# Transformer block with stick-breaking attention, gated linear attention and gated feed-forward

A Trainium2 kernel in Tile, and a series of changes to it. Each change is traced through the code, then its result is given.

The kernel normalises 16 meta tokens and 512 sequence tokens into `hnh` and `hnl`, a high and a low float32r part laid out with features on the partitions and 528 tokens along the free dimension. `proj` multiplies split weights by split activations in three matmul terms, with two token segments placed either side of a PSUM bank boundary. Four gated-linear-attention heads and four stick-breaking head pairs follow, and their gated outputs are mixed, normalised, passed through a convolutional gated feed-forward stage and added to the residual. Tiles come from SBUF pools on two sides and from two PSUM pools of two and four slots, and slots are reused by tag. The data dependencies of each tile order the engines, and `issue_after` adds a few ordering edges, each within one queue.

## The inputs

The reference program's inputs, by name, type and shape:

~~~text
x: float32 [1, 512, 1024]
meta_tokens: float32 [16, 1024]
norm_mix_pre: float32 [1, 1024]
w_in: float32 [1, 1024, 6672]
w_gk_up: float32 [1, 16, 512]
b_gk: float32 [1, 512]
gla_head_norm: float32 [1, 256]
w_sb_out: float32 [1, 512, 1024]
w_gla_out: float32 [1, 1024, 1024]
w_o: float32 [1, 1024, 1024]
norm_mix_post: float32 [1, 1024]
norm_ffn_pre: float32 [1, 1024]
w_ffn_up: float32 [1, 1024, 2816]
w_ffn_gate: float32 [1, 1024, 2816]
conv_w: float32 [1, 3, 2816]
conv_b: float32 [1, 2816]
w_ffn_down: float32 [1, 2816, 1024]
norm_ffn_post: float32 [1, 1024]
~~~

## The kernel

This version passes the check below.

~~~python
import math
from contextlib import ExitStack
import concourse.bass as bass
import concourse.tile as tile
from concourse import mybir
from concourse.masks import make_identity
from concourse._compat import with_exitstack
F32 = mybir.dt.float32
F32R = mybir.dt.float32r
I32 = mybir.dt.int32
AF = mybir.ActivationFunctionType
ALU = mybir.AluOpType
PSUM = bass.MemoryType.PSUM
P = 128
D = 1024
KT = D // P
NM = 16
SEQ = 512
T = NM + SEQ
SPLIT = 272
T0 = 14
TQ = T - T0
ALL = ((0, SPLIT), (SPLIT, T))
LATE = ((T0, SPLIT), (SPLIT, T))
OUTS = ((0, SPLIT - T0), (SPLIT - T0, TQ))
FFNS = ((0, 256), (256, TQ))
SBH, SBD = 8, 64
GH, GK, GV = 4, 128, 256
RANK = 16
FF = 2816
FT = FF // P
EPS = 1e-6
SET_LN_EXP = 6
C_SBQ, C_SBK, C_SBV = 0, 512, 1024
C_GQ, C_GK, C_GV, C_GR, C_LR = 1536, 2048, 2560, 3584, 4608
C_MSB, C_MGLA = 4624, 5648
CHUNKS = [(0, 128), (128, 128), (256, 128), (384, 128), (512, 16)]
LEVELS = (64, 32, 16, 8, 4, 2, 1)
@with_exitstack
def block_kernel(ctx: ExitStack, tc: tile.TileContext, x, meta_tokens, norm_mix_pre, w_in, w_gk_up, b_gk,
                 gla_head_norm, w_sb_out, w_gla_out, w_o, norm_mix_post, norm_ffn_pre, w_ffn_up,
                 w_ffn_gate, conv_w, conv_b, w_ffn_down, norm_ffn_post, out):
    nc = tc.nc
    pe, act, dve, pool, sp = nc.tensor, nc.scalar, nc.vector, nc.gpsimd, nc.sync
    x = x[0]
    out = out[0]
    w_in, w_gk_up, w_sb_out, w_gla_out, w_o = w_in[0], w_gk_up[0], w_sb_out[0], w_gla_out[0], w_o[0]
    w_up, w_gate, w_down = w_ffn_up[0], w_ffn_gate[0], w_ffn_down[0]
    conv_w = conv_w[0]
    psm = ctx.enter_context(tc.tile_pool(name="psm", bufs=2, space=PSUM))
    pss = ctx.enter_context(tc.tile_pool(name="pss", bufs=4, space=PSUM))
    cst = ctx.enter_context(tc.tile_pool(name="cst", bufs=1))
    wp = ctx.enter_context(tc.tile_pool(name="wp", bufs=3))
    def mmt(name):
        return psm.tile([P, 1024], F32, tag="mm", name=name)
    def pst(name):
        return pss.tile([P, 512], F32, tag="s", name=name)
    def f32(ap):
        return ap.bitcast(F32)
    def load_w(src, nk, name, hi_out=None, lo_out=None, lo_eng=pool):
        ncol = src.shape[-1]
        raw = wp.tile([P, nk, ncol], F32, tag="raw", name=f"raw_{name}")
        sp.dma_start(raw, src)
        if hi_out is None:
            hi_out = wp.tile([P, nk, ncol], F32R, tag="wh", name=f"wh_{name}", bufs=2)
            lo_out = wp.tile([P, nk, ncol], F32R, tag="wl", name=f"wl_{name}", bufs=2)
        act.copy(hi_out, raw)
        lo_eng.tensor_tensor(out=lo_out, in0=raw, in1=f32(hi_out), op=ALU.subtract)
        return hi_out, lo_out
    def cols(w, c0, n=P):
        return w[:, c0 : c0 + n].rearrange("(k p) m -> p k m", p=P)
    def proj(w, xh, xl, segs, name, apart=False):
        wh, wl = w
        nk, m = wh.shape[1], wh.shape[2]
        (l0, l1), (_, l2) = segs
        pt = mmt(f"pt_{name}")
        segs = [(pt[:m, 512 - l1 + l0 : 512], l0, l1), (pt[:m, 512 : 512 + l2 - l1], l1, l2)]
        steps = [(k, a, b) for k in range(nk) for a, b in ((wh, xh), (wh, xl), (wl, xh))]
        for grp in ([[s] for s in segs] if apart else [segs]):
            for n, (k, a, b) in enumerate(steps):
                for dst, lo, hi in grp:
                    pe.matmul(dst, a[:, k, :], b[:, k, lo:hi], start=n == 0, stop=n == len(steps) - 1)
        return pt[:m, 512 - l1 + l0 : 512 + l2 - l1]
    def rstd_of(pl, ss, n, name):
        shp = list(ss.shape)
        r0 = pl.tile(shp, F32, tag="rs_r", name=f"r0_{name}")
        act.activation(r0, ss, AF.Ln, scale=1.0 / n, bias=epst[: shp[0]])
        act.activation(r0, r0, AF.Exp, scale=-0.5)
        v = pl.tile(shp, F32, tag="rs_v", name=f"v_{name}")
        dve.tensor_scalar(out=v, in0=ss, scalar1=-0.5 / n, scalar2=-0.5 * EPS, op0=ALU.mult, op1=ALU.add)
        a = pl.tile(shp, F32, tag="rs_a", name=f"a_{name}")
        dve.tensor_tensor(out=a, in0=r0, in1=r0, op=ALU.mult)
        dve.tensor_tensor(out=a, in0=a, in1=v, op=ALU.mult)
        dve.scalar_tensor_tensor(out=a, in0=a, scalar=1.5, in1=r0, op0=ALU.add, op1=ALU.mult)
        return a
    def split(hi, lo, src):
        act.copy(hi, src)
        dve.tensor_tensor(out=lo, in0=src, in1=f32(hi), op=ALU.subtract)
    def split_v(hi, lo, src):
        dve.tensor_copy(hi, src)
        dve.tensor_tensor(out=lo, in0=src, in1=f32(hi), op=ALU.subtract)
    def tables(n):
        return act.add_instruction(mybir.InstLoadActFuncSet(
            act_func_set_id=n, name=nc.get_next_instruction_name(), engine=mybir.EngineType.Activation, ins=[], outs=[]))
    def sigmoid(pl, x, m, nm, bufs=1):
        e = pl.tile(list(x.shape), F32, tag="lse", name=f"lse{nm}", bufs=bufs)
        act.activation(e, x, AF.Abs)
        if m is not None:
            dve.tensor_scalar(out=m, in0=x, scalar1=0.0, scalar2=None, op0=ALU.min)
        act.activation(e, e, AF.Exp, scale=-1.0)
        act.activation(e, e, AF.Ln, bias=1.0)
        if m is not None:
            dve.tensor_tensor(out=e, in0=m, in1=e, op=ALU.subtract)
        else:
            dve.scalar_tensor_tensor(out=e, in0=x, scalar=0.0, in1=e, op0=ALU.min, op1=ALU.subtract)
        act.activation(e, e, AF.Exp)
        return e
    epst = cst.tile([P, 1], F32, name="epst")
    dve.memset(epst, EPS)
    tables(SET_LN_EXP)
    ident = cst.tile([P, P], F32, name="ident")
    make_identity(nc, ident)
    tri = cst.tile([P, P], F32R, name="tri")
    neg1 = cst.tile([P, P], F32R, name="neg1")
    ucum = cst.tile([P, P], F32, name="ucum")
    tmpc = cst.tile([P, P], F32, name="tmpc")
    pool.memset(tmpc, -1.0)
    pool.tensor_copy(neg1, tmpc)
    pool.affine_select(out=tmpc, in_=tmpc, compare_op=ALU.is_ge, fill=0.0, base=0, pattern=[[-1, P]], channel_multiplier=1)
    pool.tensor_copy(tri, tmpc)
    pool.memset(ucum, 1.0 / 16.0)
    pool.affine_select(out=ucum, in_=ucum, compare_op=ALU.is_ge, fill=0.0, base=0, pattern=[[1, P]], channel_multiplier=-1)
    g3bc = cst.tile([P, D], F32, name="g3bc")
    ghbc = cst.tile([P, GV], F32, name="ghbc")
    cw = cst.tile([P, 4, FT], F32, name="cw")
    p1 = ExitStack()
    ph = p1.enter_context(tc.tile_pool(name="ph", bufs=1))
    hnh = ph.tile([P, KT, T], F32R, name="hnh")
    hnl = ph.tile([P, KT, T], F32R, name="hnl")
    with tc.tile_pool(name="p0", bufs=2, side="right") as p0:
        g0bc = p0.tile([P, D], F32, name="g0bc", bufs=1)
        order = (1, 2, 0, 3, 4)
        xts = {}
        for i in order:
            rows = P if i else NM
            xts[i] = p0.tile([P, D], F32, name=f"xt{i}", bufs=1)
            sp.dma_start(xts[i][:rows], x[(i - 1) * P : i * P, :] if i else meta_tokens)
            if i == 1:
                sp.dma_start(g0bc, norm_mix_pre[0].partition_broadcast(P))
        for i in order:
            rows = P if i else NM
            t_lo = NM + (i - 1) * P if i else 0
            xt = xts[i]
            junk = p0.tile([P, D], F32, tag="junk", name=f"junk{i}", bufs=1)
            ss = p0.tile([P, 1], F32, tag="ss", name=f"ss{i}")
            act.activation(junk[:rows], xt[:rows], AF.Square, accum_out=ss[:rows])
            r = rstd_of(p0, ss[:rows], D, f"in{i}")
            xs = p0.tile([P, D], F32, tag="xs", name=f"xs{i}", bufs=3)
            if i == 0:
                act.mul(xs[:rows], xt[:rows], r)
                last_xs = pool.tensor_tensor(out=xs[:rows], in0=xs[:rows], in1=g0bc[:rows], op=ALU.mult)
            else:
                xs_dve = dve.scalar_tensor_tensor(out=xs[:rows], in0=xt[:rows], scalar=r, in1=g0bc[:rows], op0=ALU.mult, op1=ALU.mult)
            for b in range(2):
                tp = pst(f"tp{i}_{b}")
                tv = tp.rearrange("p (k t) -> p k t", k=4)[:, :, :rows]
                for k in range(4):
                    c = (4 * b + k) * P
                    pe.transpose(tv[:, k, :], xs[:rows, c : c + P], ident[:rows, :rows])
                split(hnh[:, 4 * b : 4 * b + 4, t_lo : t_lo + rows], hnl[:, 4 * b : 4 * b + 4, t_lo : t_lo + rows], tv)
    p2 = ExitStack()
    po_ = p2.enter_context(tc.tile_pool(name="po_", bufs=1, side="right"))
    oh = po_.tile([P, 8, TQ], F32R, name="oh")
    ol = po_.tile([P, 8, TQ], F32R, name="ol")
    act.dma_start(ghbc, gla_head_norm[0].partition_broadcast(P))
    with ExitStack() as pgs:
        pgc = pgs.enter_context(tc.tile_pool(name="pgc", bufs=1))
        mk = {}
        mkd = pgc.tile([P, T], F32, name="mkd")
        with tc.issue_after(last_xs.ins):
            for h in LEVELS:
                m = pgc.tile([P, 264], F32, name=f"mk{h}")
                pool.memset(m, 1.0)
                v3 = m[:, :64].rearrange("p (b i) -> p b i", i=h)
                pool.affine_select(out=v3, in_=v3, compare_op=ALU.is_ge, fill=0.0, base=0,
                                   pattern=[[-2 * h, 64 // h], [0, h]], channel_multiplier=1)
                pool.affine_select(out=v3, in_=v3, compare_op=ALU.is_ge, fill=0.0, base=h - 1,
                                   pattern=[[2 * h, 64 // h], [0, h]], channel_multiplier=-1)
                if h <= 8:
                    vt = m[:, 256:264].rearrange("p (b i) -> p b i", i=h)
                    pool.affine_select(out=vt, in_=vt, compare_op=ALU.is_ge, fill=0.0, base=-112,
                                       pattern=[[-2 * h, 8 // h], [0, h]], channel_multiplier=1)
                    pool.affine_select(out=vt, in_=vt, compare_op=ALU.is_ge, fill=0.0, base=112 + h - 1,
                                       pattern=[[2 * h, 8 // h], [0, h]], channel_multiplier=-1)
                dve.tensor_copy(m[:, 64:256].rearrange("p (c t) -> p c t", c=3), m[:, :64].unsqueeze(1).broadcast_to([P, 3, 64]))
                mk[h] = m
            pool.memset(mkd, 1.0)
            pool.affine_select(out=mkd[:, 512:], in_=mkd[:, 512:], compare_op=ALU.is_equal, fill=0.0, base=-112,
                               pattern=[[-1, 16]], channel_multiplier=1)
        dve.tensor_copy(mkd[:, :512].rearrange("p (c t) -> p c t", c=4), ident.unsqueeze(1).broadcast_to([P, 4, P]))
        G = pgc.tile([P, 5, 512], F32, name="G")
        with tc.tile_pool(name="plr", bufs=2) as plr:
            wst = plr.tile([P, KT, 48], F32R, name="wst", bufs=1)
            pool.memset(f32(wst), 0.0)
            rlr = plr.tile([P, KT, RANK], F32, name="rlr", bufs=1)
            act.dma_start(rlr, cols(w_in, C_LR, RANK))
            act.copy(wst[:, :, 0:RANK], rlr)
            dve.tensor_tensor(out=wst[:, :, 32 : 32 + RANK], in0=rlr, in1=f32(wst[:, :, 0:RANK]), op=ALU.subtract)
            wg = plr.tile([P, 512], F32R, name="wg", bufs=1)
            pool.memset(f32(wg), 0.0)
            rwg = plr.tile([RANK, 512], F32, name="rwg", bufs=1)
            act.dma_start(rwg, w_gk_up)
            with tc.issue_after(xs_dve.ins):
                for q in (0, 32, 96):
                    dve.tensor_copy(wg[q : q + RANK, :], rwg)
                dve.tensor_tensor(out=wg[64 : 64 + RANK, :], in0=rwg, in1=f32(wg[0:RANK, :]), op=ALU.subtract)
            bbc = plr.tile([P, 512], F32, name="bbc", bufs=1)
            act.dma_start(bbc, b_gk[0].partition_broadcast(P))
            pt = mmt("pt_lr")
            segs = [(pt[:48, 512 - SPLIT : 512], 0, SPLIT), (pt[:48, 512 : 512 + T - SPLIT], SPLIT, T)]
            for k in range(KT):
                for b, xx in enumerate((hnh, hnl)):
                    for dst, lo, hi in segs:
                        pe.matmul(dst, wst[:, k, :], xx[:, k, lo:hi], start=k == 0 and b == 0, stop=k == KT - 1 and b == 1)
            lr = pt[:, 512 - SPLIT : 512 + T - SPLIT]
            gst = plr.tile([P, T], F32R, name="gst", bufs=1)
            pool.memset(f32(gst), 0.0)
            act.copy(gst[0:RANK], lr[0:RANK])
            act.copy(gst[64 : 64 + RANK], lr[0:RANK])
            act.copy(gst[96 : 96 + RANK], lr[32 : 32 + RANK])
            dve.tensor_tensor(out=gst[32 : 32 + RANK], in0=lr[0:RANK], in1=f32(gst[0:RANK]), op=ALU.subtract)
            for c, (t, n) in enumerate(CHUNKS):
                pc = pst(f"pg{c}")
                pe.matmul(pc[:n], gst[:, t : t + n], wg, start=True, stop=True)
                X = plr.tile([P, 512], F32, tag="X", name=f"X{c}")
                dve.tensor_tensor(out=X[:n], in0=pc[:n], in1=bbc[:n], op=ALU.add)
                e = plr.tile([P, 512], F32, tag="e", name=f"e{c}")
                act.activation(e[:n], X[:n], AF.Abs)
                act.activation(e[:n], e[:n], AF.Exp, scale=-1.0)
                act.activation(e[:n], e[:n], AF.Ln, bias=1.0)
                dve.scalar_tensor_tensor(out=G[:n, c, :], in0=X[:n], scalar=0.0, in1=e[:n], op0=ALU.min, op1=ALU.subtract)
        def gla_proj(h):
            r = []
            for nm, c0, sc in (("k", C_GK + h * P, 1.0), ("q", C_GQ + h * P, GK ** -0.5)):
                pt = proj(load_w(cols(w_in, c0), KT, f"g{nm}{h}"), hnh, hnl, ALL, f"g{nm}{h}", apart=h == 0)
                t = pgc.tile([P, T], F32, tag=f"g{nm}", name=f"g{nm}{h}", bufs=2)
                act.mul(t, pt, sc)
                r.append(t)
            vT = pgc.tile([P, 2, T], F32, tag="gv", name=f"gv{h}", bufs=2)
            for u in range(2):
                pt = proj(load_w(cols(w_in, C_GV + (2 * h + u) * P), KT, f"gv{h}_{u}"), hnh, hnl, ALL, f"gv{h}_{u}")
                act.copy(vT[:, u, :], pt)
            return (*r, vT)
        pg = pgs.enter_context(tc.tile_pool(name="pg", bufs=1))
        sr = pg.tile([P, 8, TQ], F32, name="sr")
        def gla(h, k, q, vT):
            pt = mmt(f"cum{h}")
            for c, (t, n) in enumerate(CHUNKS):
                pe.matmul(pt[:, t : t + n], G[:n, c, h * P : (h + 1) * P], ucum[:n, :n], start=True, stop=True)
            cum = pg.tile([P, T], F32, tag="cum", name=f"cum{h}", bufs=1)
            act.copy(cum, pt[:, :T])
            attT = pg.tile([P, T], F32, tag="attT", name=f"attT{h}", bufs=1)
            pool.memset(attT, 0.0)
            for lv in LEVELS:
                n = 512 if lv >= 16 else T
                nb = n // (2 * lv)
                cv = cum[:, :n].rearrange("p (b l) -> p b l", l=2 * lv)
                Dt = pg.tile([P, T], F32, tag="D", name=f"D{h}_{lv}", bufs=2)
                dv = Dt[:, :n].rearrange("p (b l) -> p b l", l=2 * lv)
                dve.tensor_tensor(out=dv, in0=cv, in1=cv[:, :, lv - 1 : lv].broadcast_to([P, nb, 2 * lv]), op=ALU.subtract)
                act.activation(dv[:, :, lv:], dv[:, :, lv:], AF.Exp)
                act.activation(dv[:, :, :lv], dv[:, :, :lv], AF.Exp, scale=-1.0)
                kt = pg.tile([P, T], F32, tag="kt", name=f"kt{h}_{lv}", bufs=2)
                pool.memset(kt, 0.0)
                qt = pg.tile([P, 264], F32, tag="qt", name=f"qt{h}_{lv}", bufs=2)
                kv = k[:, :n].rearrange("p (b l) -> p b l", l=2 * lv)
                qv = q[:, :n].rearrange("p (b l) -> p b l", l=2 * lv)
                ktv = kt[:, :n].rearrange("p (b l) -> p b l", l=2 * lv)
                qtv = qt[:, : n // 2].rearrange("p (b l) -> p b l", l=lv)
                dve.tensor_tensor(out=ktv[:, :, :lv], in0=kv[:, :, :lv], in1=dv[:, :, :lv], op=ALU.mult)
                dve.tensor_tensor(out=qtv, in0=qv[:, :, lv:], in1=dv[:, :, lv:], op=ALU.mult)
                pl = pst(f"pl{h}_{lv}")
                for c in range(4):
                    pe.matmul(pl[:, c * 64 : c * 64 + 64], kt[:, c * P : (c + 1) * P], qt[:, c * 64 : c * 64 + 64], start=True, stop=True)
                if n == T:
                    pe.matmul(pl[:, 256:264], kt[:, 400:528], qt[:, 256:264], start=True, stop=True)
                av = attT[:, :n].rearrange("p (b l) -> p b l", l=2 * lv)[:, :, lv:]
                dve.copy_predicated(av, mk[lv][:, : n // 2].rearrange("p (b l) -> p b l", l=lv).bitcast(I32),
                                    pl[:, : n // 2].rearrange("p (b l) -> p b l", l=lv))
            pt = mmt(f"dg{h}")
            for c, (t, n) in enumerate(CHUNKS):
                s0 = t if n == P else T - P
                pe.matmul(pt[:, t : t + n], k[:, s0 : s0 + P], q[:, t : t + n], start=True, stop=True)
            dve.copy_predicated(attT, mkd.bitcast(I32), pt[:, :T])
            ah = pg.tile([P, T], F32R, tag="ah", name=f"ah{h}", bufs=1)
            al = pg.tile([P, T], F32R, tag="al", name=f"al{h}", bufs=1)
            split(ah, al, attT)
            vh = pg.tile([P, 5, GV], F32R, tag="vh", name=f"vh{h}", bufs=1)
            vl = pg.tile([P, 5, GV], F32R, tag="vl", name=f"vl{h}", bufs=1)
            for c0, ncs in ((0, 2), (2, 2), (4, 1)):
                tp = pst(f"vt{h}_{c0}")
                for c in range(ncs):
                    t = CHUNKS[c0 + c][0] if c0 + c < 4 else T - P
                    for u in range(2):
                        pe.transpose(tp[:, (2 * c + u) * P : (2 * c + u + 1) * P], vT[:, u, t : t + P], ident)
                tv = tp[:, : ncs * GV].rearrange("p (c v) -> p c v", c=ncs)
                split(vh[:, c0 : c0 + ncs, :], vl[:, c0 : c0 + ncs, :], tv)
            eq = pg.tile([P, T], F32, tag="D", name=f"eq{h}", bufs=2)
            act.activation(eq[:, P:], cum[:, P:], AF.Exp)
            dve.tensor_tensor(out=eq[:, P:], in0=eq[:, P:], in1=q[:, P:], op=ALU.mult)
            qh = pg.tile([P, T - P], F32R, tag="qh", name=f"qh{h}", bufs=1)
            ql = pg.tile([P, T - P], F32R, tag="ql", name=f"ql{h}", bufs=1)
            split(qh, ql, eq[:, P:])
            el = pg.tile([P, 4], F32, tag="el", name=f"el{h}", bufs=2)
            cc = cum[:, :512].rearrange("p (c t) -> p c t", c=4)
            act.activation(el.unsqueeze(2), cc[:, :, P - 1 : P], AF.Exp)
            kd = pg.tile([P, T], F32, tag="D", name=f"kd{h}", bufs=2)
            kdv = kd[:, :512].rearrange("p (c t) -> p c t", c=4)
            dve.tensor_tensor(out=kdv, in0=cc, in1=cc[:, :, P - 1 : P].broadcast_to([P, 4, P]), op=ALU.subtract)
            act.activation(kd[:, :512], kd[:, :512], AF.Exp, scale=-1.0)
            dve.tensor_tensor(out=kd[:, :512], in0=kd[:, :512], in1=k[:, :512], op=ALU.mult)
            tp = pst(f"kdt{h}")
            for c in range(4):
                pe.transpose(tp[:, c * P : (c + 1) * P], kd[:, c * P : (c + 1) * P], ident)
            kh = pg.tile([P, 512], F32R, tag="kh", name=f"kh{h}", bufs=1)
            kl = pg.tile([P, 512], F32R, tag="kl", name=f"kl{h}", bufs=1)
            split(kh, kl, tp)
            ob = pg.tile([P, 5, GV], F32, tag="ob", name=f"ob{h}", bufs=1)
            ss = pg.tile([P, 5], F32, tag="ss", name=f"gss{h}", bufs=2)
            dve.memset(ss, 1.0)
            junk = pg.tile([P, GV], F32, tag="gj", name=f"gj{h}", bufs=1)
            S = None
            for c, (t, n) in enumerate(CHUNKS):
                po = pst(f"po{h}_{c}")
                ops = [(ah[:, t : t + n], vh[:, c, :]), (ah[:, t : t + n], vl[:, c, :]), (al[:, t : t + n], vh[:, c, :])]
                if c:
                    a, b = qh[:, t - P : t - P + n], ql[:, t - P : t - P + n]
                    ops += [(a, Sh), (a, Sl), (b, Sh)]
                for i, (a, b) in enumerate(ops):
                    pe.matmul(po[:n, :GV], a, b, start=i == 0, stop=i == len(ops) - 1)
                act.activation(junk[:n], po[:n, :GV], AF.Square, accum_out=ss[:n, c : c + 1])
                dve.tensor_copy(ob[:n, c, :], po[:n, :GV])
                if c < 4:
                    pu = pst(f"pu{h}_{c}")
                    a, b = kh[:, c * P : (c + 1) * P], kl[:, c * P : (c + 1) * P]
                    for i, (aa, bb) in enumerate(((a, vh), (a, vl), (b, vh))):
                        pe.matmul(pu[:, :GV], aa, bb[:, c, :], start=i == 0, stop=i == 2)
                    Sn = pg.tile([P, GV], F32, tag="S", name=f"S{h}_{c}", bufs=2)
                    if c == 0:
                        dve.tensor_copy(Sn, pu[:, :GV])
                    else:
                        dve.scalar_tensor_tensor(out=Sn, in0=S, scalar=el[:, c : c + 1], in1=pu[:, :GV], op0=ALU.mult, op1=ALU.add)
                    S = Sn
                    Sh = pg.tile([P, GV], F32R, tag="Sh", name=f"Sh{h}_{c}", bufs=2)
                    Sl = pg.tile([P, GV], F32R, tag="Sl", name=f"Sl{h}_{c}", bufs=2)
                    split_v(Sh, Sl, S)
            r = rstd_of(pg, ss, GV, f"o{h}")
            for u in (2 * h, 2 * h + 1):
                pt = proj(load_w(cols(w_in, C_GR + u * P), KT, f"gr{u}"), hnh, hnl, LATE, f"gr{u}")
                act.copy(sr[:, u, :], pt)
                e = sigmoid(pg, sr[:, u, :], None, f"r{u}")
                dve.tensor_tensor(out=sr[:, u, :], in0=sr[:, u, :], in1=e, op=ALU.mult)
            for c0, ncs in ((0, 2), (2, 2), (4, 1)):
                tp = pst(f"ot{h}_{c0}")
                for c in range(ncs):
                    t, n = CHUNKS[c0 + c]
                    o = ob[:n, c0 + c, :]
                    dve.scalar_tensor_tensor(out=o, in0=o, scalar=r[:n, c0 + c : c0 + c + 1], in1=ghbc[:n], op0=ALU.mult, op1=ALU.mult)
                    for u in range(2):
                        pe.transpose(tp[:, (2 * u + c) * P : (2 * u + c) * P + n], o[:, u * P : (u + 1) * P], ident[:n, :n])
                t, e = CHUNKS[c0][0], CHUNKS[c0 + ncs - 1][0] + CHUNKS[c0 + ncs - 1][1]
                lo = max(t, T0)
                d = (slice(None), slice(2 * h, 2 * h + 2), slice(lo - T0, e - T0))
                g = pg.tile([P, 2, 256], F32, tag="gated", name=f"gated{h}_{c0}", bufs=1)[:, :, : e - lo]
                dve.tensor_tensor(out=g, in0=tp.rearrange("p (u t) -> p u t", u=2)[:, :, lo - t : e - t], in1=sr[d], op=ALU.mult)
                split(oh[d], ol[d], g)
        kqv = gla_proj(0)
        for h in range(GH):
            gla(h, *kqv)
            if h + 1 < GH:
                kqv = gla_proj(h + 1)
    pm = p1.enter_context(tc.tile_pool(name="pm", bufs=1))
    sbh = pm.tile([P, 4, T], F32R, name="sbh")
    sbl = pm.tile([P, 4, T], F32R, name="sbl")
    tg = pm.tile([P, 8, TQ], F32, name="tg")
    with tc.tile_pool(name="pa", bufs=1) as pa:
        def sb_proj(j):
            r = []
            pt = proj(load_w(cols(w_in, C_SBK + j * P), KT, f"sk{j}"), hnh, hnl, ALL, f"sk{j}")
            hi = pa.tile([P, T], F32R, tag="kh", name=f"kh{j}", bufs=2)
            lo = pa.tile([P, T], F32R, tag="kl", name=f"kl{j}", bufs=2)
            split(hi, lo, pt)
            r += [hi, lo]
            sc = SBD ** -0.5
            pt = proj(load_w(cols(w_in, C_SBQ + j * P), KT, f"sq{j}"), hnh, hnl, ALL, f"sq{j}")
            hi = pa.tile([P, 2, T], F32R, tag="qh", name=f"qh{j}", bufs=1)
            lo = pa.tile([P, 2, T], F32R, tag="ql", name=f"ql{j}", bufs=1)
            for hd in range(2):
                o, n = slice(64 * hd, 64 * hd + 64), slice(64 - 64 * hd, 128 - 64 * hd)
                pool.memset(f32(hi[n, hd, :]), 0.0)
                pool.memset(f32(lo[n, hd, :]), 0.0)
                act.mul(hi[o, hd, :], pt[o], sc)
                dve.scalar_tensor_tensor(out=lo[o, hd, :], in0=pt[o], scalar=sc, in1=f32(hi[o, hd, :]), op0=ALU.mult, op1=ALU.subtract)
            r += [hi, lo]
            pt = proj(load_w(cols(w_in, C_SBV + j * P), KT, f"sv{j}"), hnh, hnl, ALL, f"sv{j}")
            vT = pa.tile([P, T], F32, tag="vT", name=f"vT{j}", bufs=1)
            act.copy(vT, pt)
            vh = pa.tile([P, 5, P], F32R, tag="vh", name=f"svh{j}", bufs=2)
            vl = pa.tile([P, 5, P], F32R, tag="vl", name=f"svl{j}", bufs=2)
            tp = pst(f"svt{j}")
            for c in range(4):
                pe.transpose(tp[:, c * P : (c + 1) * P], vT[:, c * P : (c + 1) * P], ident)
            split(vh[:, 0:4, :], vl[:, 0:4, :], tp.rearrange("p (c v) -> p c v", c=4))
            tp = pst(f"svu{j}")
            pe.transpose(tp[:16, :P], vT[:, 512:528], ident)
            split(vh[:16, 4, :], vl[:16, 4, :], tp[:16, :P])
            return (*r, vh, vl)
        def logits(dst, k, q, hd, ks, qs, st):
            for i, (a, b) in enumerate(((k[0], q[0]), (k[0], q[1]), (k[1], q[0]))):
                pe.matmul(dst, a[:, ks], b[:, hd, qs], start=st and i == 0, stop=False, skip_group_check=True)
        def softplus(z, n, rows, nm, i):
            e = pa.tile([P, 512], F32, tag="e", name=f"e{nm}", bufs=2)
            act.activation(e[:rows, :n], z, AF.Abs)
            act.activation(e[:rows, :n], e[:rows, :n], AF.Exp, scale=-1.0)
            act.activation(e[:rows, :n], e[:rows, :n], AF.Ln, bias=1.0)
            v = pa.tile([P, 512], F32, tag="v", name=f"v{nm}", bufs=2)
            dve.scalar_tensor_tensor(out=v[:rows, :n], in0=z, scalar=0.0, in1=e[:rows, :n], op0=ALU.max, op1=ALU.add)
            return v
        def strict(ap, base, pattern):
            pool.affine_select(out=ap, in_=ap, compare_op=ALU.is_ge, fill=0.0, base=base, pattern=pattern, channel_multiplier=-1)
        def parts(src, tag, nm, rows, n, shape, bufs=1):
            hi = pa.tile(shape, F32R, tag=tag + "h", name=f"{tag}h{nm}", bufs=bufs)
            lo = pa.tile(shape, F32R, tag=tag + "l", name=f"{tag}l{nm}", bufs=bufs)
            split_v(hi[:rows, :n], lo[:rows, :n], src)
            return hi, lo
        def two(dst, lhs, hl, c1):
            for i in range(2):
                pe.matmul(dst, lhs, hl[i][c1], start=False, stop=False, skip_group_check=True)
        def weights(z, rows, n, nm, masks, tag, bufs):
            w = pa.tile([P, 512], F32, tag="w", name=f"w{nm}", bufs=2)
            act.activation(w[:rows, :n], z, AF.Exp)
            masks(w)
            return parts(w[:rows, :n], tag, nm, rows, n, [P, n], bufs)
        def sb(j, kh, kl, qh, ql, vh, vl):
            k, q = (kh, kl), (qh, ql)
            S = slice
            zs = pst(f"zs{j}")[:16, :64]
            for hd in range(2):
                R = S(64 * hd, 64 * hd + 64)
                for w, t in enumerate((0, 512)):
                    cc = 32 * hd + 16 * w
                    logits(zs[:, cc : cc + 16], k, q, hd, S(t, t + 16), S(t, t + 16), hd == 0 and w == 0)
            v = softplus(zs, 64, 16, f"s{j}", 4)
            m16 = [[0, 4], [1, 16]]
            strict(v[:16, :64].rearrange("p (a t) -> p a t", a=4), -1, m16)
            vs = parts(v[:16, :64], "vs", f"{j}", 16, 64, [P, 64])
            two(zs, tri[:16, :16], vs, (S(0, 16), S(0, 64)))
            ws = weights(zs, 16, 64, f"s{j}", lambda w: strict(w[:16, :64].rearrange("p (a t) -> p a t", a=4), -1, m16), "ws", 2)
            vsv = [a[:16, :64].rearrange("p (h w t) -> p h w t", h=2, w=2)[:, :, 1, :] for a in vs]
            z3 = pst(f"z3{j}")[:, :288]
            for hd in range(2):
                R = S(64 * hd, 64 * hd + 64)
                logits(z3[:, 144 * hd : 144 * hd + 144], k, q, hd, S(384, 512), S(384, 528), hd == 0)
            v3 = softplus(z3, 288, P, f"3{j}", 3)
            v3v = v3[:, :288].rearrange("p (h t) -> p h t", h=2)
            strict(v3v[:, :, :P], -1, [[0, 2], [1, P]])
            v3p = parts(v3[:, :288], "v3", f"{j}", P, 288, [P, 288])
            c3 = pa.tile([P, 2, 144], F32, tag="c3", name=f"c3{j}", bufs=1)
            dve.tensor_copy(c3, v3v)
            dve.tensor_tensor(out=c3[:16, :, P:], in0=c3[:16, :, P:],
                              in1=v[:16, :64].rearrange("p (h w t) -> p h w t", h=2, w=2)[:, :, 1, :], op=ALU.add)
            c3p = parts(c3.rearrange("p h t -> p (h t)"), "c3", f"{j}", P, 288, [P, 288])
            two(z3, tri, v3p, (S(0, P), S(0, 288)))
            z3t = z3.rearrange("p (h t) -> p h t", h=2)[:, :, P:]
            for i in range(2):
                pe.matmul(z3t, neg1[:16, :], vsv[i], start=False, stop=False, skip_group_check=True)
            w3 = weights(z3, P, 288, f"3{j}", lambda w: strict(w[:, :288].rearrange("p (h t) -> p h t", h=2)[:, :, :P], -1, [[0, 2], [1, P]]), "w3", 2)
            pm16 = pst(f"pm{j}")
            for hd in range(2):
                R = S(64 * hd, 64 * hd + 64)
                for i, (a, b) in enumerate(((vh, ws[0]), (vl, ws[0]), (vh, ws[1]))):
                    pe.matmul(pm16[:64, 16 * hd : 16 * hd + 16], a[:16, 0, R], b[:16, 32 * hd : 32 * hd + 16], start=i == 0, stop=i == 2)
            for hd in range(2):
                R = S(64 * hd, 64 * hd + 64)
                act.copy(sbh[R, j, 0:16], pm16[:64, 16 * hd : 16 * hd + 16])
                dve.tensor_tensor(out=sbl[R, j, 0:16], in0=pm16[:64, 16 * hd : 16 * hd + 16], in1=f32(sbh[R, j, 0:16]), op=ALU.subtract)
            for hd in range(2):
                R = S(64 * hd, 64 * hd + 64)
                done = []
                wts = []
                for i in (2, 1, 0):
                    t = max(i * P, NM)
                    n = T - t
                    nm = f"{i}{j}_{hd}"
                    z = pst(f"z{nm}")[:, :n]
                    logits(z, k, q, hd, S(i * P, i * P + P), S(t, T), True)
                    vi = softplus(z, n, P, nm, i)
                    dg = i * P + P - t
                    strict(vi[:, :dg], t - i * P - 1, [[1, dg]])
                    vp = parts(vi[:, :n], f"v{i}", nm, P, n, [P, n])
                    two(z, tri, vp, (S(0, P), S(0, n)))
                    for ip, pp in done:
                        two(z[:, ip * P - t :], neg1, pp, (S(0, P), S(0, T - ip * P)))
                    two(z[:, 384 - t :], neg1, c3p, (S(0, P), S(144 * hd, 144 * hd + 144)))
                    done.append((i, vp))
                    wts.append((i, t, weights(z, P, n, nm, lambda w: strict(w[:, :dg], t - i * P - 1, [[1, dg]]), f"w{i}", 1)))
                po = pst(f"po{j}_{hd}")
                first = True
                for i, t, wt in reversed(wts):
                    for a, b in ((vh, wt[0]), (vl, wt[0]), (vh, wt[1])):
                        pe.matmul(po[:64, t - NM :], a[:, i, R], b, start=first, stop=False, skip_group_check=True)
                        first = False
                for a, b in ((vh, w3[0]), (vl, w3[0]), (vh, w3[1])):
                    pe.matmul(po[:64, 384 - NM :], a[:, 3, R], b[:, 144 * hd : 144 * hd + 144], start=False, stop=False, skip_group_check=True)
                for a, b in ((vh, ws[0]), (vl, ws[0]), (vh, ws[1])):
                    pe.matmul(po[:64, 512 - NM :], a[:16, 4, R], b[:16, 32 * hd + 16 : 32 * hd + 32], start=False, stop=True, skip_group_check=True)
                act.copy(sbh[R, j, NM:], po[:64, :])
                dve.tensor_tensor(out=sbl[R, j, NM:], in0=po[:64, :], in1=f32(sbh[R, j, NM:]), op=ALU.subtract)
        def gated_gla(j):
            pt = proj(load_w(cols(w_in, C_MGLA + j * P), KT, f"mg{j}"), hnh, hnl, LATE, f"mg{j}")
            e = sigmoid(pa, pt, tg[:, j, :], f"g{j}")
            pt = proj(load_w(cols(w_gla_out, j * P), 8, f"go{j}"), oh, ol, OUTS, f"go{j}")
            dve.tensor_tensor(out=tg[:, j, :], in0=pt, in1=e, op=ALU.mult)
        r = sb_proj(0)
        for j in range(4):
            sb(j, *r)
            if j < 3:
                r = sb_proj(j + 1)
            gated_gla(2 * j)
            gated_gla(2 * j + 1)
    p2.close()
    p2 = ExitStack()
    pr = p2.enter_context(tc.tile_pool(name="pr", bufs=1, side="right"))
    mh = pr.tile([P, 8, TQ], F32R, name="mh")
    ml = pr.tile([P, 8, TQ], F32R, name="ml")
    woh = pr.tile([P, 8, D], F32R, name="woh")
    wol = pr.tile([P, 8, D], F32R, name="wol")
    mst = pr.tile([P, 8, 34], F32R, name="mst")
    pool.memset(f32(mst), 0.0)
    with tc.tile_pool(name="pc", bufs=2) as pc:
        for j in range(8):
            pt = proj(load_w(cols(w_in, C_MSB + j * P), KT, f"ms{j}"), hnh, hnl, LATE, f"ms{j}")
            m = pc.tile([P, TQ], F32, tag="m", name=f"m{j}")
            e = sigmoid(pc, pt, m, f"s{j}", 2)
            pt = proj(load_w(cols(w_sb_out, j * P), 4, f"so{j}"), sbh, sbl, LATE, f"so{j}")
            dve.tensor_tensor(out=e, in0=pt, in1=e, op=ALU.mult)
            dve.tensor_tensor(out=e, in0=e, in1=tg[:, j, :], op=ALU.add)
            split_v(mh[:, j, :], ml[:, j, :], e)
            dve.tensor_copy(mst[:, j, 0:2], f32(mh[:, j, 0:2]))
            dve.tensor_copy(mst[:, j, 32:34], f32(ml[:, j, 0:2]))
            load_w(cols(w_o, j * P), 8, f"o{j}", hi_out=woh[:, :, j * P : (j + 1) * P], lo_out=wol[:, :, j * P : (j + 1) * P])
    p1.close()
    pf = ctx.enter_context(tc.tile_pool(name="pf", bufs=1))
    hb = pf.tile([P, 4, D], F32, name="hb")
    p3 = ExitStack()
    pn = p3.enter_context(tc.tile_pool(name="pn", bufs=1))
    h2h = pn.tile([P, KT, TQ], F32R, name="h2h")
    h2l = pn.tile([P, KT, TQ], F32R, name="h2l")
    act.dma_start(g3bc, norm_ffn_post[0].partition_broadcast(P))
    with tc.tile_pool(name="pw", bufs=1) as pw:
        g1bc = pw.tile([P, D], F32, name="g1bc")
        g2bc = pw.tile([P, D], F32, name="g2bc")
        act.dma_start(g1bc, norm_mix_post[0].partition_broadcast(P))
        act.dma_start(g2bc, norm_ffn_pre[0].partition_broadcast(P))
        cr = pw.tile([FT, 4, P], F32, name="cr")
        act.dma_start(cr[:, 0:3, :], conv_w.rearrange("r (m p) -> m r p", p=P))
        act.dma_start(cr[:, 3, :], conv_b[0].rearrange("(m p) -> m p", p=P))
        tp = pst("cwt")
        for r in range(4):
            pe.transpose(tp[:, r * FT : (r + 1) * FT], cr[:, r, :], ident[:FT, :FT])
        act.copy(cw, tp[:, : 4 * FT].rearrange("p (r m) -> p r m", r=4))
        def mixed(i):
            pt = mmt(f"wo{i}")
            n = P if i else 34
            for hf in range(2):
                c = slice(hf * 512, hf * 512 + 512)
                if i:
                    t = (i - 1) * P + NM - T0
                    ops = [(a[:, k, t : t + P], b[:, k, c]) for k in range(8) for a, b in ((mh, woh), (mh, wol), (ml, woh))]
                else:
                    ops = [(mst[:, k, :], b[:, k, c]) for k in range(8) for b in (woh, wol)]
                for q, (a, b) in enumerate(ops):
                    pe.matmul(pt[:n, c], a, b, start=q == 0, stop=q == len(ops) - 1)
            return pt
        for i in (1, 2, 3, 4, 0):
            n = P if i else NM - T0
            t = (i - 1) * P if i else SEQ
            xt = pw.tile([P, D], F32, tag="xr", name=f"xr{i}", bufs=2)
            act.dma_start(xt[:n], x[t : t + P, :] if i else meta_tokens[T0:, :])
            pt = mixed(i)
            hh = hb[:, i - 1, :] if i else pw.tile([P, D], F32, tag="hs", name="h0", bufs=2)
            if not i:
                low = pw.tile([P, D], F32, tag="hs", name="low", bufs=2)
                act.copy(low[:n], pt[32 : 32 + n])
                dve.tensor_tensor(out=low[:n], in0=pt[:n], in1=low[:n], op=ALU.add)
                pt = low
            ss = pw.tile([P, 1], F32, tag="ss", name=f"wss{i}", bufs=2)
            act.activation(hh[:n], pt[:n], AF.Square, accum_out=ss[:n])
            r = rstd_of(pw, ss[:n], D, f"mix{i}")
            dve.scalar_tensor_tensor(out=hh[:n], in0=pt[:n], scalar=r, in1=g1bc[:n], op0=ALU.mult, op1=ALU.mult)
            dve.tensor_tensor(out=hh[:n], in0=hh[:n], in1=xt[:n], op=ALU.add)
            hs = pw.tile([P, D], F32, tag="hs", name=f"hs{i}", bufs=2)
            ss2 = pw.tile([P, 1], F32, tag="ss2", name=f"wst{i}", bufs=2)
            act.activation(hs[:n], hh[:n], AF.Square, accum_out=ss2[:n])
            r = rstd_of(pw, ss2[:n], D, f"ffn{i}")
            dve.scalar_tensor_tensor(out=hs[:n], in0=hh[:n], scalar=r, in1=g2bc[:n], op0=ALU.mult, op1=ALU.mult)
            for b in range(2):
                tp = pst(f"ht{i}_{b}")
                tv = tp.rearrange("p (k t) -> p k t", k=4)[:, :, :n]
                for k in range(4):
                    c = (4 * b + k) * P
                    pe.transpose(tv[:, k, :], hs[:n, c : c + P], ident[:n, :n])
                split(h2h[:, 4 * b : 4 * b + 4, t : t + n], h2l[:, 4 * b : 4 * b + 4, t : t + n], tv)
    p2.close()
    pq = ctx.enter_context(tc.tile_pool(name="pq", bufs=1, side="right"))
    fh = pq.tile([P, FT, SEQ], F32R, name="fh")
    fl = pq.tile([P, FT, SEQ], F32R, name="fl")
    with tc.tile_pool(name="pu", bufs=2) as pu:
        for m in range(FT):
            pt = proj(load_w(cols(w_up, m * P), KT, f"up{m}"), h2h, h2l, FFNS, f"up{m}", apart=m < 2)
            y = pu.tile([P, SEQ], F32, tag="y", name=f"cy{m}")
            act.activation(y, pt[:, 0:SEQ], AF.Identity, scale=cw[:, 2, m : m + 1], bias=cw[:, 3, m : m + 1])
            for r, d in ((1, 1), (0, 2)):
                c = cw[:, r, m : m + 1]
                dve.scalar_tensor_tensor(out=y[:, d:], in0=pt[:, : SEQ - d], scalar=c, in1=y[:, d:], op0=ALU.mult, op1=ALU.add)
                dve.scalar_tensor_tensor(out=y[:, :d], in0=pt[:, TQ - d :], scalar=c, in1=y[:, :d], op0=ALU.mult, op1=ALU.add)
            last_gelu = act.activation(y, y, AF.Gelu_apprx_tanh)
            wh, wl = load_w(cols(w_gate, m * P), KT, f"ga{m}")
            pg_ = pst(f"ga{m}")
            for lo, hi in ((0, 256), (256, 512)) if m < 2 else ((0, 512),):
                for k in range(KT):
                    for q, (a, b) in enumerate(((wh, h2h), (wh, h2l), (wl, h2h))):
                        pe.matmul(pg_[:, lo:hi], a[:, k, :], b[:, k, lo:hi], start=lo == 0 and k == 0 and q == 0,
                                  stop=k == KT - 1 and q == 2, skip_group_check=True)
            dve.tensor_tensor(out=y, in0=pg_, in1=y, op=ALU.mult)
            split(fh[:, m, :], fl[:, m, :], y)
    with tc.issue_after(last_gelu.ins):
        tables(SET_LN_EXP)
    p3.close()
    with tc.tile_pool(name="pd", bufs=1) as pd:
        QC = 256
        wdh = pd.tile([P, FT, QC], F32R, name="wdh")
        wdl = pd.tile([P, FT, QC], F32R, name="wdl")
        pos = [mmt("d01"), mmt("d23")]
        p4 = [pst(f"dq{i}") for i in range(4)]
        ssq = pd.tile([P, 4, 3], F32, name="ssq")
        def down(c0, ncol, dsts):
            step = 1024 // ncol
            for k0 in range(0, FT, step):
                nk = min(step, FT - k0)
                wh, wl = load_w(w_down[k0 * P : (k0 + nk) * P, c0 : c0 + ncol].rearrange("(k p) m -> p k m", p=P), nk, f"d{c0}_{k0}")
                for kk in range(nk):
                    k = k0 + kk
                    for i in range(4):
                        t = slice(i * P, i * P + P)
                        for q, (a, b) in enumerate(((fh, wh), (fh, wl), (fl, wh))):
                            pe.matmul(dsts[i], a[:, k, t], b[:, kk, :], start=k == 0 and q == 0, stop=k == FT - 1 and q == 2)
        junk = pd.tile([P, 512], F32, name="dj")
        yb = pd.tile([P, 4, D], F32, name="yb")
        def stats(i, src, c0, q):
            n = src.shape[-1]
            act.activation(junk[:, :n], src, AF.Square, accum_out=ssq[:, i, q : q + 1])
            dve.tensor_tensor(out=yb[:, i, c0 : c0 + n], in0=src, in1=g3bc[:, c0 : c0 + n], op=ALU.mult)
        d0 = [pos[i // 2][:, (i % 2) * 512 : (i % 2) * 512 + 512] for i in range(4)]
        down(0, 512, d0)
        for i in range(4):
            stats(i, d0[i], 0, 0)
        down(512, QC, [p4[i][:, :QC] for i in range(4)])
        for i in range(4):
            stats(i, p4[i][:, :QC], 512, 1)
        for k0 in range(0, FT, 4):
            nk = min(4, FT - k0)
            load_w(w_down[k0 * P : (k0 + nk) * P, 768:].rearrange("(k p) m -> p k m", p=P), nk, f"e{k0}",
                   hi_out=wdh[:, k0 : k0 + nk, :], lo_out=wdl[:, k0 : k0 + nk, :])
        pl = [mmt("e01"), mmt("e23")]
        for i in range(4):
            dst = pl[i // 2][:, (i % 2) * 512 : (i % 2) * 512 + QC]
            t = slice(i * P, i * P + P)
            for k in range(FT):
                for q, (a, b) in enumerate(((fh, wdh), (fh, wdl), (fl, wdh))):
                    pe.matmul(dst, a[:, k, t], b[:, k, :], start=k == 0 and q == 0, stop=k == FT - 1 and q == 2)
            stats(i, dst, 768, 2)
            s1 = pd.tile([P, 1], F32, tag="s1", name=f"s1_{i}", bufs=2)
            dve.tensor_reduce(out=s1, in_=ssq[:, i, :], op=ALU.add, axis=mybir.AxisListType.X)
            r = rstd_of(pd, s1, D, f"out{i}")
            for hf in range(2):
                c = slice(hf * 512, hf * 512 + 512)
                dve.scalar_tensor_tensor(out=yb[:, i, c], in0=yb[:, i, c], scalar=r, in1=hb[:, i, c], op0=ALU.mult, op1=ALU.add)
                (sp if hf else act).dma_start(out[i * P : (i + 1) * P, c], yb[:, i, c])
_INS = ["x", "meta_tokens", "norm_mix_pre", "w_in", "w_gk_up", "b_gk", "gla_head_norm", "w_sb_out", "w_gla_out", "w_o",
        "norm_mix_post", "norm_ffn_pre", "w_ffn_up", "w_ffn_gate", "conv_w", "conv_b", "w_ffn_down", "norm_ffn_post"]
_OUTS = [((1, SEQ, D), "float32")]
def kernel(**inputs):
    import numpy as _np
    import concourse.bacc as _bacc
    import concourse.tile as _tile
    from concourse.bass_utils import run_bass_kernel_spmd as _run
    nc = _bacc.Bacc("TRN2", target_bir_lowering=False, num_devices=1)
    arrays, args = {}, []
    for name in _INS:
        a = _np.ascontiguousarray(inputs[name])
        arrays[f"in_{name}_dram"] = a
        args.append(nc.dram_tensor(f"in_{name}_dram", a.shape, mybir.dt.from_np(a.dtype), kind="ExternalInput").ap())
    for i, (shape, dtype) in enumerate(_OUTS):
        args.append(nc.dram_tensor(f"out_{i}_dram", shape, mybir.dt.from_np(_np.dtype(dtype)), kind="ExternalOutput").ap())
    with _tile.TileContext(nc, schedule_with_timeline_sim=True) as tc:
        block_kernel(tc, *args)
    r = _run(nc, [arrays], core_ids=[0])
    return r.results[0]["out_0_dram"]
~~~

## The check

Each version is built for the chip and then run in the instruction-level simulator with its race detector on. The run must end, and the outputs must be finite and agree with the reference within bounds. A version can fail by a data race (a PSUM bank conflict among them), a semaphore race, a deadlock, NaN or inf, wrong values, a read of memory that it has not written, or a refusal by the build. The simulator fills memory that was never written with NaN and refuses most reads of bytes that still belong to an earlier tile. Tile gives a tile its slot at its first write; tiles of one tag take their slots in the order in which the code first writes them, while other ready work may be reordered; a deadlock over slots is found when the kernel is built.

## Change 1, to the kernel above

~~~diff
--- before.py
+++ after.py
@@ -138,18 +138,48 @@
     hnh = ph.tile([P, KT, T], F32R, name="hnh")
     hnl = ph.tile([P, KT, T], F32R, name="hnl")
     with tc.tile_pool(name="p0", bufs=2, side="right") as p0:
+        grow = p0.tile([1, D], F32, name="grow", bufs=1)
+        sp.dma_start(grow, norm_mix_pre)
+        ones = p0.tile([1, P], F32, name="ones", bufs=1)
+        dve.memset(ones, 1.0)
+        xts = {}
+        for i in (1, 2, 0, 3, 4):
+            if i:
+                xts[i] = p0.tile([P, D], F32, name=f"xt{i}", bufs=1)
+                sp.dma_start(xts[i], x[(i - 1) * P : i * P, :])
+            else:
+                xm = p0.tile([P, P], F32, name="xm", bufs=1)
+                sp.dma_start(xm, meta_tokens.rearrange("t (k p) -> (t k) p", p=P))
+                gm = p0.tile([P, P], F32, name="gm", bufs=1)
+                for t in range(0, P, KT):
+                    act.dma_start(gm[t : t + KT], norm_mix_pre[0].rearrange("(k p) -> k p", p=P))
+        pt = mmt("g0")
+        for hf in range(2):
+            c = slice(hf * 512, hf * 512 + 512)
+            pe.matmul(pt[:, c], ones, grow[:, c], start=True, stop=True)
         g0bc = p0.tile([P, D], F32, name="g0bc", bufs=1)
-        order = (1, 2, 0, 3, 4)
-        xts = {}
-        for i in order:
-            rows = P if i else NM
-            xts[i] = p0.tile([P, D], F32, name=f"xt{i}", bufs=1)
-            sp.dma_start(xts[i][:rows], x[(i - 1) * P : i * P, :] if i else meta_tokens)
-            if i == 1:
-                sp.dma_start(g0bc, norm_mix_pre[0].partition_broadcast(P))
-        for i in order:
-            rows = P if i else NM
-            t_lo = NM + (i - 1) * P if i else 0
+        act.copy(g0bc, pt)
+        same = p0.tile([P, P], F32, name="same", bufs=1)
+        pool.memset(same, 1.0)
+        sv = same.rearrange("p (t k) -> p t k", k=KT)
+        pool.affine_select(out=sv, in_=sv, compare_op=ALU.is_ge, fill=0.0, base=0, pattern=[[-KT, NM], [0, KT]], channel_multiplier=1)
+        sel = pool.affine_select(out=sv, in_=sv, compare_op=ALU.is_ge, fill=0.0, base=KT - 1, pattern=[[KT, NM], [0, KT]], channel_multiplier=-1)
+        def meta():
+            ss = p0.tile([P, 1], F32, name="ssm", bufs=1)
+            jm = p0.tile([P, P], F32, name="jm", bufs=1)
+            act.activation(jm, xm, AF.Square, accum_out=ss)
+            tp = pst("ssm")
+            pe.matmul(tp[:, :1], same, ss, start=True, stop=True)
+            st = p0.tile([P, 1], F32, name="stm", bufs=1)
+            dve.tensor_copy(st, tp[:, :1])
+            r = rstd_of(p0, st, D, "inm")
+            xs = p0.tile([P, P], F32, name="xsm", bufs=1)
+            dve.scalar_tensor_tensor(out=xs, in0=xm, scalar=r, in1=gm, op0=ALU.mult, op1=ALU.mult)
+            tp = pst("tpm")
+            pe.transpose(tp[:, :P], xs, ident)
+            split(hnh[:, :, :NM], hnl[:, :, :NM], tp[:, :P].rearrange("p (t k) -> p k t", k=KT))
+        for i in range(1, 5):
+            t_lo, rows = NM + (i - 1) * P, P
             xt = xts[i]
             junk = p0.tile([P, D], F32, tag="junk", name=f"junk{i}", bufs=1)
             ss = p0.tile([P, 1], F32, tag="ss", name=f"ss{i}")
@@ -177,7 +207,7 @@
         pgc = pgs.enter_context(tc.tile_pool(name="pgc", bufs=1))
         mk = {}
         mkd = pgc.tile([P, T], F32, name="mkd")
-        with tc.issue_after(last_xs.ins):
+        with tc.issue_after(sel.ins):
             for h in LEVELS:
                 m = pgc.tile([P, 264], F32, name=f"mk{h}")
                 pool.memset(m, 1.0)
~~~

The change loads the norm gain as one row spread to `g0bc` by a matmul, defines `meta()` for the meta tokens in a 128-row layout, runs the main loop over tiles 1 to 4, and ties the masks to `sel`. Two things are to be checked: whether the first `NM` columns of `hnh` and `hnl` are written before `proj` reads them, and whether `g0bc` holds the gain on every partition.

`for i in range(1, 5):` sets `t_lo, rows = NM + (i - 1) * P, P`, so the loop's `split` calls write columns 16 to 143, 144 to 271, 272 to 399 and 400 to 527 of `hnh` and `hnl`. Columns 0 to 15 are written by `split(hnh[:, :, :NM], hnl[:, :, :NM], ...)`, which stands inside `def meta():`. The name `meta` occurs only in that definition, so its body issues nothing, and the kept branch `if i == 0:` is never taken.

The `pt_lr` group reads `xx[:, k, lo:hi]` with the segment `0, SPLIT`. At `k == 0` and `b == 0` that is `hnh[:, 0, 0:272]`, of which 16 columns have no writer for a dependency to wait on. `gla_proj(0)` with `ALL` also begins with `hnh` from column 0, so either group meets `hnh` before `hnl`.

For the gain, `ones` is one row of 128 ones, and each half of `grow` gives 512 columns on 128 partitions before `act.copy(g0bc, pt)`. `g0bc` is right, but the unwritten token columns are still read.

Verdict: it reads memory that it has not written, or goes out of bounds.

Result: the version read memory that it had not written, or went out of bounds.

~~~text
RuntimeError: Attempt to read data for sbuf tensor hnh_91 (id: 15) accessed memory that's partially uninitialized
~~~

## Change 2, to the kernel above

~~~diff
--- before.py
+++ after.py
@@ -210,10 +210,9 @@
             pool.memset(f32(wg), 0.0)
             rwg = plr.tile([RANK, 512], F32, name="rwg", bufs=1)
             act.dma_start(rwg, w_gk_up)
-            with tc.issue_after(xs_dve.ins):
-                for q in (0, 32, 96):
-                    dve.tensor_copy(wg[q : q + RANK, :], rwg)
-                dve.tensor_tensor(out=wg[64 : 64 + RANK, :], in0=rwg, in1=f32(wg[0:RANK, :]), op=ALU.subtract)
+            for q in (0, 32, 96):
+                dve.tensor_copy(wg[q : q + RANK, :], rwg)
+            dve.tensor_tensor(out=wg[64 : 64 + RANK, :], in0=rwg, in1=f32(wg[0:RANK, :]), op=ALU.subtract)
             bbc = plr.tile([P, 512], F32, name="bbc", bufs=1)
             act.dma_start(bbc, b_gk[0].partition_broadcast(P))
             pt = mmt("pt_lr")
~~~

The change removes the `issue_after(xs_dve.ins)` block, so the four vector instructions that fill `wg` carry no added ordering edge. Two things are to be checked: whether each write of `wg` still follows the memset of `wg` and the load of `rwg`, and whether the vector queue can complete with these instructions placed ahead of the work that produces `xs`.

`pool.memset(f32(wg), 0.0)` writes all 128 partitions of `wg`, and `act.dma_start(rwg, w_gk_up)` fills `rwg`. The three copies read `rwg` and write rows 0–15, 32–47 and 96–111 of `wg`; the subtraction writes rows 64–79 and reads `rwg` and rows 0–15. The memset shares bytes with all four, and the copy into rows 0–15 shares bytes with the subtraction, so the memset before the four, that copy before the subtraction, and the load before its readers come from the tiles themselves. The dropped edge pointed at the product into `xs`, which touches neither `wg` nor `rwg`.

`wg` and `rwg` are single `bufs=1` tiles of `plr`, a pool whose bytes do not overlap those of `p0`, so their slots wait for no `xs`. The four instructions become ready only after the memset and the load are placed. Should the memset stand behind the masks and `last_xs` on GpSimd, the vector steps that make `r` for tile 0 were placed before it, hence before the copies. Otherwise the memset needs no vector result. Every wait points to earlier placed work, so the vector queue drains.

Verdict: it passes the check.

Result: the version passed the check.

## Change 3, to the kernel above

~~~diff
--- before.py
+++ after.py
@@ -176,28 +176,27 @@
     with ExitStack() as pgs:
         pgc = pgs.enter_context(tc.tile_pool(name="pgc", bufs=1))
         mk = {}
+        for h in LEVELS:
+            m = pgc.tile([P, 264], F32, name=f"mk{h}")
+            pool.memset(m, 1.0)
+            v4 = m[:, :256].rearrange("p (c b i) -> p c b i", c=4, i=h)
+            pool.affine_select(out=v4, in_=v4, compare_op=ALU.is_ge, fill=0.0, base=0,
+                               pattern=[[0, 4], [-2 * h, 64 // h], [0, h]], channel_multiplier=1)
+            pool.affine_select(out=v4, in_=v4, compare_op=ALU.is_ge, fill=0.0, base=h - 1,
+                               pattern=[[0, 4], [2 * h, 64 // h], [0, h]], channel_multiplier=-1)
+            if h <= 8:
+                vt = m[:, 256:264].rearrange("p (b i) -> p b i", i=h)
+                pool.affine_select(out=vt, in_=vt, compare_op=ALU.is_ge, fill=0.0, base=-112,
+                                   pattern=[[-2 * h, 8 // h], [0, h]], channel_multiplier=1)
+                pool.affine_select(out=vt, in_=vt, compare_op=ALU.is_ge, fill=0.0, base=112 + h - 1,
+                                   pattern=[[2 * h, 8 // h], [0, h]], channel_multiplier=-1)
+            mk[h] = m
         mkd = pgc.tile([P, T], F32, name="mkd")
-        with tc.issue_after(last_xs.ins):
-            for h in LEVELS:
-                m = pgc.tile([P, 264], F32, name=f"mk{h}")
-                pool.memset(m, 1.0)
-                v3 = m[:, :64].rearrange("p (b i) -> p b i", i=h)
-                pool.affine_select(out=v3, in_=v3, compare_op=ALU.is_ge, fill=0.0, base=0,
-                                   pattern=[[-2 * h, 64 // h], [0, h]], channel_multiplier=1)
-                pool.affine_select(out=v3, in_=v3, compare_op=ALU.is_ge, fill=0.0, base=h - 1,
-                                   pattern=[[2 * h, 64 // h], [0, h]], channel_multiplier=-1)
-                if h <= 8:
-                    vt = m[:, 256:264].rearrange("p (b i) -> p b i", i=h)
-                    pool.affine_select(out=vt, in_=vt, compare_op=ALU.is_ge, fill=0.0, base=-112,
-                                       pattern=[[-2 * h, 8 // h], [0, h]], channel_multiplier=1)
-                    pool.affine_select(out=vt, in_=vt, compare_op=ALU.is_ge, fill=0.0, base=112 + h - 1,
-                                       pattern=[[2 * h, 8 // h], [0, h]], channel_multiplier=-1)
-                dve.tensor_copy(m[:, 64:256].rearrange("p (c t) -> p c t", c=3), m[:, :64].unsqueeze(1).broadcast_to([P, 3, 64]))
-                mk[h] = m
-            pool.memset(mkd, 1.0)
-            pool.affine_select(out=mkd[:, 512:], in_=mkd[:, 512:], compare_op=ALU.is_equal, fill=0.0, base=-112,
-                               pattern=[[-1, 16]], channel_multiplier=1)
-        dve.tensor_copy(mkd[:, :512].rearrange("p (c t) -> p c t", c=4), ident.unsqueeze(1).broadcast_to([P, 4, P]))
+        pool.memset(mkd, 1.0)
+        vd = mkd[:, :512].rearrange("p (c t) -> p c t", c=4)
+        pool.affine_select(out=vd, in_=vd, compare_op=ALU.is_equal, fill=0.0, base=0, pattern=[[0, 4], [-1, P]], channel_multiplier=1)
+        pool.affine_select(out=mkd[:, 512:], in_=mkd[:, 512:], compare_op=ALU.is_equal, fill=0.0, base=-112,
+                           pattern=[[-1, 16]], channel_multiplier=1)
         G = pgc.tile([P, 5, 512], F32, name="G")
         with tc.tile_pool(name="plr", bufs=2) as plr:
             wst = plr.tile([P, KT, 48], F32R, name="wst", bufs=1)
~~~

The change builds the `mk` masks and `mkd` wholly on GpSimd with a block dimension of step 0 in the patterns over `v4` and `vd`, drops the vector copies, and removes the ordering edge on `last_xs`. Two things are to be checked: whether the patterns over `v4` and `vd` give every 64-column and 128-column block the values the copies gave, and whether the GpSimd queue can complete with mask work free to precede the product into `xs`.

In `v4` the pattern `[[0, 4], [-2 * h, 64 // h], [0, h]]` gives the block index `c` a step of 0. The two selects keep 1.0 where `2*h*b <= p <= 2*h*b + h - 1`, for each of the four 64-column blocks. That is the condition the replaced code set in columns 0 to 63 and copied to 64 to 255. In `vd`, `[[0, 4], [-1, P]]` with `is_equal` keeps 1.0 where `p == t` in each 128-column block, which is the identity that was copied from `ident`. The tail selects on `vt` and `mkd[:, 512:]` keep their former bases, so all masks are equal to the former ones.

The mask work is 7 memsets and 22 selects for `mk`, then 1 memset and 2 selects for `mkd`. Each touches only its own tile in `pgc`, a pool whose bytes do not overlap those of `p0`, so none needs a result or a slot from another engine. Placed ahead of the product into `xs`, these 32 instructions finish unaided and the product then runs; it reads no mask, so the queue completes.

Verdict: it passes the check.

Result: the version passed the check.

## Change 4, on top of change 3

~~~diff
--- before.py
+++ after.py
@@ -156,11 +156,11 @@
             act.activation(junk[:rows], xt[:rows], AF.Square, accum_out=ss[:rows])
             r = rstd_of(p0, ss[:rows], D, f"in{i}")
             xs = p0.tile([P, D], F32, tag="xs", name=f"xs{i}", bufs=3)
-            if i == 0:
+            if i in (0, 3):
                 act.mul(xs[:rows], xt[:rows], r)
-                last_xs = pool.tensor_tensor(out=xs[:rows], in0=xs[:rows], in1=g0bc[:rows], op=ALU.mult)
+                pool.tensor_tensor(out=xs[:rows], in0=xs[:rows], in1=g0bc[:rows], op=ALU.mult)
             else:
-                xs_dve = dve.scalar_tensor_tensor(out=xs[:rows], in0=xt[:rows], scalar=r, in1=g0bc[:rows], op0=ALU.mult, op1=ALU.mult)
+                dve.scalar_tensor_tensor(out=xs[:rows], in0=xt[:rows], scalar=r, in1=g0bc[:rows], op0=ALU.mult, op1=ALU.mult)
             for b in range(2):
                 tp = pst(f"tp{i}_{b}")
                 tv = tp.rearrange("p (k t) -> p k t", k=4)[:, :, :rows]
@@ -209,10 +209,9 @@
             pool.memset(f32(wg), 0.0)
             rwg = plr.tile([RANK, 512], F32, name="rwg", bufs=1)
             act.dma_start(rwg, w_gk_up)
-            with tc.issue_after(xs_dve.ins):
-                for q in (0, 32, 96):
-                    dve.tensor_copy(wg[q : q + RANK, :], rwg)
-                dve.tensor_tensor(out=wg[64 : 64 + RANK, :], in0=rwg, in1=f32(wg[0:RANK, :]), op=ALU.subtract)
+            for q in (0, 32, 96):
+                dve.tensor_copy(wg[q : q + RANK, :], rwg)
+            dve.tensor_tensor(out=wg[64 : 64 + RANK, :], in0=rwg, in1=f32(wg[0:RANK, :]), op=ALU.subtract)
             bbc = plr.tile([P, 512], F32, name="bbc", bufs=1)
             act.dma_start(bbc, b_gk[0].partition_broadcast(P))
             pt = mmt("pt_lr")
~~~

The change scales input tile 3 on ScalarE and GpSimd as tile 0 is scaled, and removes the ordering edge on the `wg` copies. Two things are to be checked: whether `act.mul` into `xs` for tile 3 can get its slot once the transposes of tile 1 are done, without a cycle through the queues, and whether the `wg` writes still follow its memset and the load of `rwg`.

`xs` has `bufs=3` and the tiles are first written in the order 1, 2, 0, 3, 4, so tile 3 takes the slot of tile 1 once the eight transposes of tile 1 have read it. Those transposes write `tp1_0` and `tp1_1`, the first two of the four slots of tag `s`, so they need no earlier PSUM tile freed. They read `ident` and the vector product of tile 1, which needs the Square, Ln and Exp of tile 1 on ScalarE. `act.mul` for tile 3 becomes ready only after all of these are placed, so it stands behind them on ScalarE.

The GpSimd product of tile 3 then waits on that `act.mul`, and masks ahead of it wait on no other engine. Multiplying by `r` and then by `g0bc` gives the same product.

For `wg`, the copies overwrite bytes of `pool.memset(f32(wg), 0.0)` and read the `rwg` that `act.dma_start(rwg, w_gk_up)` fills. Both dependencies come from the tile accesses, and the subtraction likewise follows the copy into rows 0 to 15. Both orders hold without the edge.

Verdict: it passes the check.

Result: the version passed the check.

## Change 5, on top of change 4

~~~diff
--- before.py
+++ after.py
@@ -540,7 +540,7 @@
             pt = proj(load_w(cols(w_in, C_MSB + j * P), KT, f"ms{j}"), hnh, hnl, LATE, f"ms{j}")
             m = pc.tile([P, TQ], F32, tag="m", name=f"m{j}")
             e = sigmoid(pc, pt, m, f"s{j}", 2)
-            pt = proj(load_w(cols(w_sb_out, j * P), 4, f"so{j}"), sbh, sbl, LATE, f"so{j}")
+            pt = proj(load_w(cols(w_sb_out, j * P), 4, f"so{j}"), sbh, sbl, OUTS, f"so{j}")
             dve.tensor_tensor(out=e, in0=pt, in1=e, op=ALU.mult)
             dve.tensor_tensor(out=e, in0=e, in1=tg[:, j, :], op=ALU.add)
             split_v(mh[:, j, :], ml[:, j, :], e)
~~~

The change passes `OUTS` in place of `LATE` as the column segments of the `w_sb_out` projection of `sbh` and `sbl`. Two things are to be checked: whether the columns of `sbh` and `sbl` that `OUTS` selects are the same tokens that `e` and `tg[:, j, :]` hold, and whether the two segments fit their PSUM banks and give a result `TQ` wide.

`sbh` and `sbl` are `[P, 4, T]` tiles whose column is the token index, 0 to 527. `e` comes from the `ms{j}` projection with `LATE`, `((14, 272), (272, 528))`, so its column `c` is token `c + 14`. `tg[:, j, :]` is also cut by `LATE`, and its other factor `oh` is stored at `lo - T0`, so there too column `c` is token `c + 14`. `OUTS` is `((0, 258), (258, 514))`; on `sbh` it selects tokens 0 to 513, so column `c` of the product is token `c`. `dve.tensor_tensor(out=e, in0=pt, in1=e, op=ALU.mult)` therefore gates each attention output with the gate of the token 14 later.

The segments are 258 and 256 columns wide, as with `LATE`. They occupy `pt` columns 254 to 511 and 512 to 767, each inside one bank of 512 fp32 values, and the result is 514 wide, so no shape reveals the shift.

`mixed` takes output row `s` from column `s + 2`, meant to be token `s + 16`, and the attention term there belongs to token `s + 2`. Every output row takes its attention term from the wrong token.

Verdict: it gives wrong values.

Result: the version gave wrong values.

~~~text
output 0 (1, 512, 1024): relative error 3.759e-01 (under 2e-2 is asked for); farthest at (0, 151, 916): -2.1754331588745117 for -14.075666427612305
~~~
